# A change to a kernel

A Trainium2 kernel in Tile. Each change is traced through the code before it is run; then its result is given, and at the end why.

## The inputs

From the reference program:

~~~python
D_MODEL = 1024
BATCH = 1
SEQ = 256
DEPTH = 1
N_META = 16
EPS = 1e-6
BLOCK = 128
D_RNN = D_MODEL
RG_BLOCKS = 8
RG_BS = D_RNN // RG_BLOCKS
CONV_W = 4
RG_C = 8.0
MLA_HEADS = 16
Q_LORA = 384
KV_LORA = 256
QK_NOPE = 64
QK_ROPE = 32
V_DIM = 64
ROPE_BASE = 10000.0
PEER_HEADS = 8
PEER_NKEYS = 128
PEER_EXPERTS = PEER_NKEYS * PEER_NKEYS
PEER_QDIM = 256
PEER_TOPK = 16
IN_SIZES = (D_RNN, D_RNN, Q_LORA, KV_LORA, QK_ROPE, D_MODEL, D_MODEL)
IN_SPLITS = tuple(int(s) for s in np.cumsum(IN_SIZES)[:-1])
D_IN = int(sum(IN_SIZES))
DEPTH_2 = 2
N_A_LAYERS = DEPTH_2 // 2
N_B_LAYERS = DEPTH_2 - N_A_LAYERS
HEAD_DIM = 64
SB_HEADS = D_MODEL // HEAD_DIM
SWA_Q_HEADS = D_MODEL // HEAD_DIM
SWA_KV_HEADS = 4
SWA_GROUP = SWA_Q_HEADS // SWA_KV_HEADS
WINDOW = 128
Q_BLOCK = 128
D_FF = 2816
ROPE_THETA = 10000.0
RMS_EPS = 1e-6
FFN_RES_SCALE = 0.5
_drawn_inputs = setup_inputs
def setup_inputs(seed=0):
    out = dict(first_inputs(seed))
    for name, value in second_inputs(seed + 1).items():
        if name != "x":
            out[name + "_2"] = value
    return out
def setup_inputs(seed=0):
    import zlib
    import numpy as np
    out = dict(_drawn_inputs(seed))
    spreads = {}
    factors = {'norm1_g': 3.878,
     'rg_ba': 8.0,
     'rg_bx': 7.241,
     'q_norm_g': 7.607,
     'kv_norm_g': 7.747,
     'final_g': 4.714,
     'ffn1_norm_2': 4.788,
     'mix_norm_2': 3.901,
     'ffn2_norm_2': 5.967,
     'kv_norm_2': 8.0,
     'swa_sinks_2': 53.056,
     'final_norm_2': 8.289}
    for name, (base, spread) in spreads.items():
        noise = np.random.default_rng([zlib.crc32(name.encode()), seed]).standard_normal(out[name].shape)
        drawn = base * np.exp(spread * noise) if base else spread * noise
        out[name] = __import__('jax').numpy.asarray(drawn.astype(out[name].dtype))
    for name, factor in factors.items():
        out[name] = (out[name] * factor).astype(out[name].dtype)
    return out
~~~

## The kernel

This version passes the check below. Parts that the changes do not touch are left out, as marked.

~~~python
from contextlib import ExitStack
import numpy as np
import concourse.bass as bass
import concourse.tile as tile
from concourse import mybir
F32 = mybir.dt.float32
F32R = mybir.dt.float32r
U32 = mybir.dt.uint32
AF = mybir.ActivationFunctionType
OP = mybir.AluOpType
AX = mybir.AxisListType
PSUM = bass.MemoryType.PSUM
D = 1024
KB = 8
NM = 16
S = 256
T = NM + S
EPS = 1e-6
NEG = -1e30
HEADS = 16
FF = 2816
NF = FF // 128
EXP_BLOCKS = 128
NU1 = 66
NU2 = 62
PACE = 1.7
QB = 6
BURST = 1.4
NBURST = 14
NG = S // 4
PV = {}
# ... lines 32 to 37 left out
NPV = _off
CST = {}
_off = 0
for _n, _w in (("ident", 128), ("ones", 128), ("iota", 128), ("half", 2)):
    CST[_n] = (_off, _w)
    _off += _w
NCST = _off
# ... lines 45 to 53 left out
    C2[_n] = (_off, _w)
    _off += _w
NC2 = _off
SHIFT = {'norm2': 192, 'f10': 32, 'mix0': 32, 'f20': 224, 'kvn2': 32, 'f11': 208, 'mix1': 32, 'f21': 80}
class Pool:
    def __init__(self, pool, unit=64):
        self.pool, self.unit = pool, unit
    def tile(self, shape, dt, shift=None, **kw):
        n, o = int(np.prod(shape[1:])), (shift or 0) // 4
        m = -(-(n if shift is None else n + 60) // self.unit) * self.unit
        if m == n:
            return self.pool.tile(list(shape), dt, **kw)
        t = self.pool.tile([shape[0], m], dt, **kw)[:, o:o + n]
        names = "abcde"[:len(shape) - 1]
        sizes = dict(zip(names, shape[1:]))
        return t if len(names) == 1 else t.rearrange(f"p ({' '.join(names)}) -> p {' '.join(names)}", **sizes)
def sbuf(ctx, tc, name, bufs, unit=64):
    return Pool(ctx.enter_context(tc.tile_pool(name=name, bufs=bufs)), unit)
class Slots:
    def __init__(self):
        self.all, self.occ, self.clock = [], {}, 0
    def add(self, ap, until=1 << 30):
        self.all.append([ap, until, self.clock])
    def take(self, j):
        free = [s for s in self.all if j < s[1] and not any(o is s for o in self.occ.values())]
        if not free:
            return None
        s = min(free, key=lambda s: (s[1], s[2]))
        self.occ[j] = s
        return s[0]
    def free(self, j):
        self.clock += 1
        self.occ.pop(j)[2] = self.clock
class Norm:
    def __init__(self, net, pool, h, scale, junk, outs, final=None):
        self.net, self.pool, self.h, self.scale, self.junk = net, pool, h, scale, junk
        self.outs, self.final = outs, final
        self.x = final[0] if final else net.halves(h)
        self.ss = pool.tile([128, 4], F32, name="ss")
        self.s2 = pool.tile([128, 4], F32, name="s2") if final else None
        self.p = None
    def take(self, i, acc):
        nc, tb = self.net.nc, i // 2
# ... lines 97 to 101 left out
        else:
            nc.vector.scalar_tensor_tensor(self.h[:, tb, s], acc, self.scale, self.h[:, tb, s], op0=OP.mult, op1=OP.add)
        if self.final:
            nc.vector.tensor_mul(out=self.x[i], in0=self.h[:, tb, s], in1=self.final[1][i % 2])
        if i < 3:
            self.square(i)
    def square(self, i):
        act = self.net.nc.scalar.activation
        s = slice((i % 2) * 512, (i % 2) * 512 + 512)
        act(self.junk[i], self.h[:, i // 2, s], AF.Square, scale=1.0 / 32, accum_out=self.ss[:, i:i + 1])
        if self.final:
            act(self.junk[i], self.x[i], AF.Square, scale=1.0 / 32, accum_out=self.s2[:, i:i + 1])
    def trans(self, i):
        net, (tb, hf) = self.net, divmod(i, 2)
        if self.p is None:
            bk = [net.ps.tile([128, 512], F32, name="b", tag="b") for _ in range(4)]
            self.p = [bk[k // 2][:, (k % 2) * S:(k % 2 + 1) * S] for k in range(KB)]
        for j in range(4):
            net.nc.tensor.transpose(self.p[4 * hf + j][:, tb * 128:tb * 128 + 128], self.x[i][:, j * 128:j * 128 + 128],
                                    net.ident)
    def finish(self):
        net = self.net
        (hi, lo), gain = self.outs[0]
        for hf in range(2):
            if hf:
                self.trans(3)
                self.square(3)
            for k in range(4 * hf, 4 * hf + 4):
                net.split(hi[:, k, :], lo[:, k, :], self.p[k], gain[:, k:k + 1])
    def more(self):
        for (hi, lo), gain in self.outs[1:]:
            for k in range(KB):
                self.net.split(hi[:, k, :], lo[:, k, :], self.p[k], gain[:, k:k + 1])
    def factor(self):
        net, nc, half = self.net, self.net.nc, self.net.c("half")[:, 0:1]
        self.r = r = self.pool.tile([128, 8], F32, name="r")
        for tb in range(2):
            q, t, r12 = (r[:, 2 * i + tb:2 * i + tb + 1] for i in (0, 1, 3))
            a, b = slice(2 * tb, 2 * tb + 1), slice(2 * tb + 1, 2 * tb + 2)
            if self.final:
                nc.gpsimd.tensor_scalar(q, self.ss[:, a], self.ss[:, b], EPS, op0=OP.add, op1=OP.add)
                nc.gpsimd.tensor_add(out=t, in0=self.s2[:, a], in1=self.s2[:, b])
                nc.gpsimd.tensor_scalar(t, q, EPS, t, op0=OP.mult, op1=OP.add)
                nc.gpsimd.tensor_tensor(out=r12, in0=t, in1=half, op=OP.pow)
            else:
                net.rstd(r12, self.ss[:, a], self.ss[:, b])
        return r[:, 6:8]
    def spread(self, pool):
        net = self.net
        p = net.bank(S)
        for tb in range(2):
            d = net.diag(pool, self.r[:, 6 + tb:7 + tb], tb)
            net.nc.tensor.matmul(p[:, tb * 128:tb * 128 + 128], net.ones, d, start=True, stop=True)
        self.rb = pool.tile([128, S], F32, name="rb", bufs=1)
        net.nc.scalar.activation(self.rb, p, AF.Copy)
        return self.rb
class Net:
    def __init__(self, ctx, tc, A):
        self.tc, self.nc, self.A = tc, tc.nc, A
        self.base = sbuf(ctx, tc, "base", 1)
        self.ps = ctx.enter_context(tc.tile_pool(name="ps", bufs=4, space=PSUM))
        self.plan, self.di, self.si, self.li, self.ci = [], 0, 0, 0, 0
        self.raw, self.hi, self.lo = {}, {}, {}
        self.rs, self.hs, self.ls = Slots(), Slots(), Slots()
        self.places(self.base, 2, 4, 4)
        self.RA, self.SA, self.done = 6, 3, 0
        self.b2 = 1 << 30
        self.cst = self.base.tile([128, NCST], F32, name="cst")
        self.pv = self.base.tile([128, NPV], F32, name="pv")
        self.ident = self.c("ident")
        self.ones = self.c("ones")
    def places(self, pool, nr, nh, nl, until=1 << 30):
        for n, k, sl in (("raw", nr, self.rs), ("whi", nh, self.hs), ("wlo", nl, self.ls)):
            for i in range(k):
                dt = F32 if n == "raw" else F32R
                sl.add(pool.tile([128, 1024], dt, name=f"{n}{i}", bufs=1), until)
    def c(self, n):
        o, w = CST[n]
        return self.cst[:, o:o + w]
    def g(self, n, k=None):
        o, w = PV[n]
        return self.pv[:, o:o + w] if k is None else self.pv[:, o + k:o + k + 1]
# ... lines 184 to 205 left out
    def prefetch(self, i):
        nc = self.nc
        while self.di < min(i + self.RA, len(self.plan)):
            j = self.di
            t = self.rs.take(j)
            if t is None:
                break
            self.raw[j] = t
            nc.sync.dma_start(out=t, in_=self.plan[j])
            self.di += 1
    def losplits(self, n):
        while self.li <= n and self.li < self.si:
            j = self.li
            t = self.ls.take(j)
            if t is None:
                assert j > self.ci
                break
            self.lo[j] = t
            self.nc.vector.tensor_sub(out=t, in0=self.raw.pop(j), in1=self.hi[j].bitcast(F32))
            self.rs.free(j)
            self.li += 1
    def chunk(self):
        i = self.ci
        self.pump(i)
        self.ci += 1
        return self.hi.pop(i), self.lo.pop(i)
    def chunks(self, n):
        i = self.ci
        self.pump(i, 5)
        self.losplits(i + n - 1)
        self.ci += n
        return [(self.hi.pop(j), self.lo.pop(j)) for j in range(i, i + n)]
    def lin_b(self, ps, w, c0, xT, nk, n0, n1):
        self.lin_bs([(ps, w)], c0, xT, nk, n0, n1)
    def lin_bs(self, pairs, c0, xT, nk, n0, n1, ks=None):
        mm = self.nc.tensor.matmul
        xhi, xlo = xT
        for k in ks or range(nk):
            s = slice(c0 + k * 128, c0 + (k + 1) * 128)
            for ps, (whi, wlo) in pairs:
                mm(ps, whi[:, s], xhi[:, k, n0:n1], start=(k == 0), stop=False)
                mm(ps, whi[:, s], xlo[:, k, n0:n1], start=False, stop=False)
                mm(ps, wlo[:, s], xhi[:, k, n0:n1], start=False, stop=(k == nk - 1))
    def row_a(self, acc, w, xT, k, first, last):
        mm = self.nc.tensor.matmul
        whi, wlo = w
        xhi, xlo = xT
        for tb in range(2):
            t = slice(tb * 128, (tb + 1) * 128)
            for h in range(2):
                mm(acc[tb * 2 + h], xhi[:, k, t], whi[:, h * 512:(h + 1) * 512], start=first, stop=False)
            for h in range(2):
                mm(acc[tb * 2 + h], xhi[:, k, t], wlo[:, h * 512:(h + 1) * 512], start=False, stop=False)
            for h in range(2):
                mm(acc[tb * 2 + h], xlo[:, k, t], whi[:, h * 512:(h + 1) * 512], start=False, stop=last)
    def accs(self, n):
        return [self.ps.tile([128, 512], F32, name="acc", tag="acc")[:, :S] for _ in range(n)]
    def acc4(self):
        return [self.ps.tile([128, 512], F32, name="acc", tag="acc") for _ in range(4)]
    def bank(self, n=512, p=128):
        t = self.ps.tile([128, 512], F32, name="b", tag="b")
        return t[:p, :n]
    def split(self, hi, lo, src, scale=None):
        nc = self.nc
        if scale is None:
            nc.scalar.activation(hi, src, AF.Copy)
            nc.vector.tensor_sub(out=lo, in0=src, in1=hi.bitcast(F32))
        else:
            nc.scalar.activation(hi, src, AF.Identity, scale=scale)
            nc.vector.scalar_tensor_tensor(lo, src, scale, hi.bitcast(F32), op0=OP.mult, op1=OP.subtract)
    def tail(self, acc, rows, norm=None):
        mm = self.nc.tensor.matmul
        n = len(rows)
        for i in range(4):
            t = slice((i // 2) * 128, (i // 2) * 128 + 128)
            c = slice((i % 2) * 512, (i % 2) * 512 + 512)
            for j, ((whi, wlo), (xhi, xlo), k) in enumerate(rows):
                mm(acc[i], xhi[:, k, t], whi[:, c], start=False, stop=False)
                mm(acc[i], xhi[:, k, t], wlo[:, c], start=False, stop=False)
                mm(acc[i], xlo[:, k, t], whi[:, c], start=False, stop=j == n - 1)
            if norm:
                norm.take(i, acc[i])
        if norm:
            norm.finish()
    def rstd(self, r, a, b, p=128):
        nc = self.nc
        nc.gpsimd.tensor_scalar(r, a, b, EPS, op0=OP.add, op1=OP.add)
        nc.gpsimd.tensor_tensor(out=r, in0=r, in1=self.c("half")[:p, 0:1], op=OP.pow)
    def diag(self, pool, r, tb):
        d = pool.tile([128, 128], F32, name=f"dg{tb}", bufs=1)
        self.nc.vector.tensor_scalar(d, self.ident, r, None, op0=OP.mult)
        return d
    def residual(self, pool, h, acc, scale, final=None, ahead=False):
# ... lines 299 to 301 left out
        ss = pool.tile([128, 4], F32, name="ss")
        s2 = pool.tile([128, 4], F32, name="s2")
        r = pool.tile([128, 8], F32, name="r")
        dg = []
        for tb in range(2):
# ... lines 307 to 334 left out
    def to_T(self, outs, x, dg, by_k=False):
        nc = self.nc
        bk = [self.ps.tile([128, 512], F32, name=n, tag=n) for n in ("b", "b", "acc", "acc", "acc", "acc")]
        p = [bk[k][:, :S] if k < 6 else bk[k - 2][:, S:2 * S] for k in range(KB)]
        order = [(tb, k) for tb in range(2) for k in range(KB)]
        for tb, k in sorted(order, key=lambda o: o[::-1]) if by_k else order:
            xb = x[2 * tb + k // 4][:, (k % 4) * 128:(k % 4 + 1) * 128]
            nc.tensor.matmul(p[k][:, tb * 128:tb * 128 + 128], xb, dg[tb], start=True, stop=True)
        def out(hi, lo, gain):
            for k in range(KB):
                self.split(hi[:, k, :], lo[:, k, :], p[k], gain[:, k:k + 1])
        (hi, lo), gain = outs[0]
# ... lines 347 to 349 left out
    def halves(h):
        return [h[:, i // 2, (i % 2) * 512:(i % 2) * 512 + 512] for i in range(4)]
    def bcast(self, dst, src, n):
        self.nc.scalar.dma_start(out=dst, in_=bass.AP(tensor=src.tensor, offset=src.offset, ap=[[0, 128], [1, n]]))
    def plan_block1(self):
        A, p = self.A, self.plan
# ... lines 356 to 368 left out
    def block1(self, h, spool):
        nc, tc, A = self.nc, self.tc, self.A
        mm = nc.tensor.matmul
        with ExitStack() as ctx:
# ... lines 373 to 376 left out
            def T8(name, dt=F32, n=T):
                t = big.tile([128, KB, T], dt, name=name, tag="t8")
                return t if n == T else t[:, :, :n]
            def T1(name, shape, dt=F32):
                n = shape[0] * shape[1]
                t = big.tile([128, KB * T], dt, name=name, tag="t8")[:, :n]
                return t.rearrange("p (a b) -> p a b", b=shape[1])
            def W1(n=T):
                return sm.tile([128, T], F32, name="w1", bufs=5)[:, :n]
# ... lines 386 to 392 left out
            c1 = one.tile([128, NC1], F32, name="c1")
# ... lines 394 to 403 left out
            ss = sm.tile([128, 6], F32, name="ss")
            sq = T1("sq", (2, D))
            r = sm.tile([128, 2], F32, name="r")
            rm = sm.tile([16, 1], F32, name="rm")
            dm = sm.tile([16, 16], F32, name="dm")
            g1 = self.g("norm1")
            hs = self.halves(h)
            def sums(i, x, acc, dve):
                c = sq[:x.shape[0], i // 2, (i % 2) * 512:(i % 2) * 512 + 512]
                if dve:
                    nc.vector.scalar_tensor_tensor(c, x, 1.0 / 1024, x, op0=OP.mult, op1=OP.mult, accum_out=acc)
                else:
                    nc.scalar.activation(c, x, AF.Square, scale=1.0 / 32, accum_out=acc)
# ... lines 417 to 437 left out
            krr = one.tile([128, T], F32, name="krr")
            ckvT = (one.tile([128, 2, T], F32R, name="ckvhi"), one.tile([128, 2, T], F32R, name="ckvlo"))
            cqT = (one.tile([128, 3, S], F32R, name="cqhi"), one.tile([128, 3, S], F32R, name="cqlo"))
            CB = ((ckv, 2, 256, T, self.g("kvn"), ckvT, ((0, 128), (128, 128), (256, 16))),
                  (cq, 3, 384, S, self.g("qn"), cqT, ((0, 128), (128, 128))))
            cs = sm.tile([128, 5], F32, name="cs", bufs=1)
            def cnorm1():
                nc.vector.memset(cs, 1.0)
                col = 0
                for src, nb, n, width, gain, dst, tbs in CB:
# ... lines 448 to 452 left out
                    for t0, m in tbs:
                        jk = sm.tile([128, 128], F32, name="cd", bufs=5)
# ... lines 455 to 459 left out
            def cnorm2():
                col, ds = 0, []
                for src, nb, n, width, gain, dst, tbs in CB:
                    for t0, m in tbs:
                        d = sm.tile([128, 128], F32, name="cd", bufs=5)
                        nc.vector.tensor_scalar(d[:m, :m], self.ident[:m, :m], cs[:m, col:col + 1], None, op0=OP.mult)
                        ds.append(d)
                        col += 1
                return ds
            def cnorm2mm(ds):
                ps = []
                for src, nb, n, width, gain, dst, tbs in CB:
                    p = self.bank(width)
                    ps.append(p)
                    for t0, m in tbs:
                        d = ds.pop(0)
                        mm(p[:, t0:t0 + m], self.ones[:m, :], d[:m, :m], start=True, stop=True)
                return ps
            def cnorm3(i, p):
                src, nb, n, width, gain, dst, tbs = CB[i]
                ys = []
                for b in range(nb):
                    ys.append(W1(width))
                    nc.vector.scalar_tensor_tensor(ys[b], src[:, b, :], gain[:, b:b + 1], p, op0=OP.mult, op1=OP.mult)
                    nc.scalar.activation(dst[0][:, b, :], ys[b], AF.Copy)
                return i, ys
            def cnorm4(i, ys):
                hi, lo = CB[i][5]
                for b, y in enumerate(ys):
                    nc.vector.tensor_sub(out=lo[:, b, :], in0=y, in1=hi[:, b, :].bitcast(F32))
# ... lines 490 to 504 left out
            NKT = 4
            kts = [one.tile([128, T], F32, name=f"kt{i}") for i in range(NKT)]
# ... lines 507 to 510 left out
            xrp = [one.tile([128, T + 3], F32, name=f"xrp{i}") for i in range(2)]
# ... lines 512 to 514 left out
            def rgates(c):
                for w, b, dst in ((rga, "ba", rr), (rgx, "bx", iy)):
                    p = self.bank(T)
                    mm(p, w[:, c, :], y[:, c, :], start=True, stop=True)
                    nc.scalar.activation(dst[:, c, :], p, AF.Sigmoid, bias=self.g(b, c))
                nc.gpsimd.tensor_mul(out=iy[:, c, :], in0=iy[:, c, :], in1=y[:, c, :])
# ... lines 521 to 554 left out
            v = one.tile([128, 3, D], F32, name="v")
# ... lines 556 to 567 left out
            c8 = one.tile([128, 16], F32, name="c8")
            with ExitStack() as c2:
                tmp = sbuf(c2, tc, "b1lam", 1, 8)
                e, d, z, z2, q = (tmp.tile([128, 8], F32, name=n) for n in ("le", "ld", "lz", "lz2", "lq"))
# ... lines 572 to 591 left out
            def rnn_exp(c):
                nc.scalar.activation(a[:, c, :], rr[:, c, :], AF.Exp, scale=c8[:, c:c + 1])
                nc.scalar.activation(rr[:, c, :], rr[:, c, :], AF.Tanh, scale=c8[:, 8 + c:9 + c])
                st["d", c] = d = W1()
                nc.gpsimd.tensor_mul(out=d, in0=a[:, c, :], in1=a[:, c, :])
            def rnn_u2(c):
                d = st.pop(("d", c))
                nc.vector.scalar_tensor_tensor(rr[:, c, :], d, 1.0, rr[:, c, :], op0=OP.add, op1=OP.mult)
            def rnn_scan(c):
                u = W1()
                nc.gpsimd.tensor_mul(out=u, in0=rr[:, c, :], in1=iy[:, c, :])
                hs = W1()
                nc.vector.tensor_tensor_scan(hs, a[:, c, :], u, 0.0, op0=OP.mult, op1=OP.add)
                nc.gpsimd.tensor_mul(out=gel[:, c, :], in0=hs[:, NM:], in1=gel[:, c, :])
# ... lines 606 to 608 left out
            RNG = ((0, 0, 144), (1, 144, 416))
            def proj(pr):
# ... lines 611 to 614 left out
                qp = sm.tile([128, 2, S], F32, name="qp")
# ... lines 616 to 619 left out
                p = self.ps.tile([128, 512], F32, name="acc", tag="acc")[:, :T]
# ... lines 621 to 623 left out
            def gate(i):
                p = self.bank(S)
                self.lin_b(p, self.chunk(), 0, n1, KB, NM, T)
                nc.scalar.activation(sg[i // 8][:, i % 8, :], p, AF.Copy)
            def score(hh):
                qp, kt = st.pop(("q", hh)), kts[hh % NKT]
                p = self.ps.tile([128, 512], F32, name="acc", tag="acc")
                mm(p[:, 0:144], qp[:, 0:128], kt[:, 0:144], start=True, stop=True)
                mm(p[:, 144:416], qp[:, 128:256], kt, start=True, stop=True)
                s = sm.tile([128, 416], F32, name="s", bufs=3)
                mx = sm.tile([128, 6], F32, name="mx", bufs=3)
# ... lines 635 to 642 left out
                st["s", hh] = (s, mx)
            def norm(hh):
                s, mx = st["s", hh]
                nc.vector.reciprocal(mx[:, 4:6], mx[:, 4:6])
                for j, c0, c1_ in RNG:
                    nc.vector.tensor_scalar(s[:, c0:c1_], s[:, c0:c1_], mx[:, 4 + j:5 + j], None, op0=OP.mult)
            def transp(hh):
# ... lines 650 to 656 left out
                pt = sm.tile([128, 384], F32, name="pt")
                nc.scalar.activation(pt, p, AF.Copy)
                ptm = sm.tile([16, S], F32, name="ptm")
                nc.vector.tensor_copy(out=ptm, in_=pm)
                st["p", hh] = (pt, ptm)
            def pv(hh):
# ... lines 663 to 665 left out
                if hh % 2 == 0:
                    st["o"] = self.ps.tile([128, 512], F32, name="acc", tag="acc")
# ... lines 668 to 704 left out
            ya = [self.ps.tile([128, 512], F32, name="acc", tag="acc")[:, :S] for _ in range(2)]
# ... lines 706 to 740 left out
    def plan_peer(self):
        A, p = self.A, self.plan
        V = A["peer_v"]
# ... lines 744 to 759 left out
    def peer(self, h, dg, spool):
        nc, tc, A = self.nc, self.tc, self.A
        mm = nc.tensor.matmul
        with ExitStack() as ctx:
            one = sbuf(ctx, tc, "p1", 1)
            wctx = ctx.enter_context(ExitStack())
            ring = one.tile([128, EXP_BLOCKS, S], F32, name="ring")
            work = sbuf(wctx, tc, "p2", 1).tile([128, 2560], F32, name="work")
            top = ring[:, 112:, :].rearrange("p a b -> p (a b)")
            used = [0, 0]
            def carve(shape, dt=F32, src=0):
                n = int(np.prod(shape))
                t = (top, work)[src][:, used[src]:used[src] + n]
                used[src] += n
                assert used[src] <= (4096, 2560)[src]
                t = t if dt == F32 else t.bitcast(dt)
                names = "abcde"[:len(shape)]
                return t.rearrange(f"p ({' '.join(names)}) -> p {' '.join(names)}", **dict(zip(names, shape)))
# ... lines 778 to 801 left out
            def query(hd, units):
# ... lines 803 to 819 left out
                units += [unit(hd, s, (0,)), unit(hd, s, (1,))] if hd == 0 else [unit(hd, s, (0, 1))]
            def top16(vals, idx, src, scr):
                nc.vector.max(out=vals[:, 0:8], in_=src)
                nc.vector.max_index(out=idx[:, 0:8], in_max=vals[:, 0:8], in_values=src)
                nc.vector.match_replace(out=scr, in_to_replace=vals[:, 0:8], in_values=src, imm_value=-3e38)
                yield
                nc.vector.max(out=vals[:, 8:16], in_=scr)
                nc.vector.max_index(out=idx[:, 8:16], in_max=vals[:, 8:16], in_values=scr)
                yield
# ... lines 829 to 855 left out
            def ublock(b):
                n = 4 * built[0]
                if b < NU1 + 2:
                    if b % 2 == 0:
                        pair["p"] = self.ps.tile([128, 512], F32, name="b", tag="b")
# ... lines 861 to 875 left out
            def topk_step(n):
                for _ in range(n):
                    if cur[0] is None:
                        if not units:
                            return
                        cur[0] = units.pop(0)
                    if next(cur[0], "end") == "end":
                        cur[0] = None
# ... lines 884 to 914 left out
            for c0, n in ((0, 2), (2, 1)):
                p = self.ps.tile([128, 512], F32, name="acc", tag="acc")
# ... lines 917 to 927 left out
            def onehots(g):
                if g >= NG:
                    return
                t0 = 4 * g
                e, a = et[g % 3], at[g % 2]
                for i in range(4):
                    nc.scalar.activation(e[:, i, :], iota, AF.Abs, bias=rT[:, 1, t0 + i:t0 + i + 1])
                nc.scalar.activation(e, e, AF.Relu, scale=-1.0, bias=1.0)
                for i in range(4):
                    nc.vector.tensor_scalar(a[:, i, :], iota, rT[:, 0, t0 + i:t0 + i + 1], rT[:, 2, t0 + i:t0 + i + 1],
                                            op0=OP.is_equal, op1=OP.mult)
                st[g] = (e, a)
            def group(g, nb):
                t0 = 4 * g
                e, a = st.pop(g)
                p = self.ps.tile([128, 512], F32, name="acc", tag="acc")
                for i in range(4):
                    mm(p[:, i * 128:(i + 1) * 128], e[:, i, :], a[:, i, :], start=True, stop=True)
                pg = p.rearrange("p (t b) -> p b t", b=128)
                onehots(g + 2)
                nc.vector.tensor_mul(out=ring[:, :nb, t0:t0 + 4], in0=pg[:, :nb, :], in1=ring[:, :nb, t0:t0 + 4])
                if nb < EXP_BLOCKS:
                    nc.scalar.activation(ring[:, nb:, t0:t0 + 4], pg[:, nb:, :], AF.Copy)
                built[0] = g + 1
# ... lines 952 to 965 left out
            def coef(b2):
                hi, lo = cT[b2] = cp.tile([128, 2, S], F32R, name="chi"), cp.tile([128, 2, S], F32R, name="clo")
                self.split(hi.rearrange("p a b -> p (a b)"), lo.rearrange("p a b -> p (a b)"),
                           ring[:, 2 * b2:2 * b2 + 2, :].rearrange("p a b -> p (a b)"))
            def room(b, n=4):
                return ring[:, b:b + n, :].rearrange("p a b -> p (a b)")
# ... lines 972 to 1008 left out
    def plan_ffn(self, l, f):
        A, p = self.A, self.plan
        wi, wo = A[f"ffn{f}_in"][l], A[f"ffn{f}_out"][l]
        for j in range(NF):
            p.append(wi[2 * j])
            p.append(wi[2 * j + 1])
            if 2 <= j < NF - 1:
                p.append(wo[(j - 2) * 128:(j - 1) * 128, :])
        for j in range(NF - 3, NF):
            p.append(wo[j * 128:(j + 1) * 128, :])
    def plan_block2(self):
        A, p = self.A, self.plan
        self.b2 = len(p)
        self.plan_ffn(0, 1)
        for k in range(8):
# ... lines 1024 to 1038 left out
            p.append(A["swa_o"][k])
        self.plan_ffn(1, 2)
    def xT(self, pool, tag="x", shift=0):
        return tuple(pool.tile([128, KB, S], F32R, shift=shift, name=tag + n) for n in ("hi", "lo"))
    def ffn(self, sm, xT, n0, norm=None):
        nc = self.nc
        acc = None
        hT = {}
        for j in range(NF):
            if j == 0:
                pg, pu = self.accs(2)
                self.lin_bs(list(zip((pg, pu), self.chunks(2))), 0, xT, KB, 0, S)
                rb = n0.spread(sm)
            else:
                pg, pu = self.bank(S), self.bank(S)
                self.lin_b(pg, self.chunk(), 0, xT, KB, 0, S)
                self.lin_b(pu, self.chunk(), 0, xT, KB, 0, S)
            s = sm.tile([128, S], F32, name="silu")
            nc.vector.tensor_mul(out=s, in0=pg, in1=rb)
            nc.scalar.activation(s, s, AF.Silu)
            nc.vector.tensor_mul(out=pu, in0=pu, in1=rb)
            nc.vector.tensor_mul(out=s, in0=s, in1=pu)
            hi = sm.tile([128, 1, S], F32R, name="fhi", bufs=4)
            lo = sm.tile([128, 1, S], F32R, name="flo", bufs=4)
            self.split(hi[:, 0, :], lo[:, 0, :], s)
            hT[j] = (hi, lo)
            if 2 <= j < NF - 1:
                if j == 2:
                    acc = self.acc4()
                self.row_a(acc, self.chunk(), hT.pop(j - 2), 0, j == 2, False)
        self.tail(acc, [(w, hT.pop(NF - 3 + i), 0) for i, w in enumerate(self.chunks(3))], norm)
        return acc
    def out_proj(self, oT, norm):
        acc = self.acc4()
        for k in range(KB - 3):
            self.row_a(acc, self.chunk(), oT, k, k == 0, False)
            yield
        self.tail(acc, [(w, oT, KB - 3 + i) for i, w in enumerate(self.chunks(3))], norm)
        yield
    def stick(self, pool, sm, xT, cc, n0, norm):
        nc = self.nc
        mm = nc.tensor.matmul
        v = pool.tile([128, 2, D], F32, name="sbv")
        oT = self.xT(pool, "o")
        acc = self.acc4()
        for k in range(KB):
            self.row_a(acc, self.chunk(), xT, k, k == 0, k == KB - 1)
        rb = n0.spread(sm)
# ... lines 1087 to 1089 left out
        smask = cc["smask"][:, None, :].to_broadcast([128, 2, 128])
        def diag(t):
            return t.rearrange("p (a b) -> p a b", b=128)[:, 0:3:2, :]
        NG = 4
        qk, Z, E, LB = {}, {}, {}, {}
        def X(c):
            qk[c] = []
            for n, sc in (("q", 0.125), ("k", 1.0)):
                p = self.bank(S)
                self.lin_b(p, self.chunk(), 0, xT, KB, 0, S)
                t = sm.tile([128, S], F32, name="sb" + n)
                nc.vector.scalar_tensor_tensor(t, p, sc, rb, op0=OP.mult, op1=OP.mult)
                qk[c].append(t)
        def zz(c):
            q, k = qk.pop(c)
            for j in range(2):
                r = slice(j * 64, j * 64 + 64)
                p = self.ps.tile([128, 512], F32, name="acc", tag="acc")[:, :384]
                mm(p[:, 0:256], k[r, 0:128], q[r, :], start=True, stop=True)
                mm(p[:, 256:384], k[r, 128:256], q[r, 128:256], start=True, stop=True)
                e = sm.tile([128, 384], F32, name="e", bufs=3 * NG)
                nc.scalar.activation(e, p, AF.Abs)
                z = sm.tile([128, 384], F32, name="z", bufs=2 * NG)
# ... lines 1113 to 1115 left out
        def logs(g):
            for i in range(g * NG, g * NG + NG):
                e, z = E[i], Z[i]
                nc.scalar.activation(e, e, AF.Ln, bias=1.0)
                lb = sm.tile([128, 384], F32, name="lb", bufs=NG)
                nc.vector.scalar_tensor_tensor(lb, z, 0.0, e, op0=OP.min, op1=OP.subtract)
                nc.vector.tensor_sub(out=z, in0=lb, in1=z)
                nc.gpsimd.tensor_mul(out=diag(z), in0=diag(z), in1=smask)
                LB[i] = lb
        def suffix(g):
            for i in range(g * NG, g * NG + NG):
                z = Z.pop(i)
                p = self.bank(384)
                mm(p, cc["tri"], z, start=True, stop=False)
                mm(p[:, 128:256], self.ones, z[:, 256:384], start=False, stop=True)
                nc.vector.tensor_add(out=LB[i], in0=LB[i], in1=p)
        def weights(g):
            for i in range(g * NG, g * NG + NG):
                nc.scalar.activation(E[i], LB.pop(i), AF.Exp)
                nc.vector.tensor_mul(out=diag(E[i]), in0=diag(E[i]), in1=smask)
        def outs(g):
            for i in range(g * NG, g * NG + NG):
                w = E.pop(i)
                if i % 2 == 0:
                    tag = "acc" if g < n - 2 else "b"
                    po = self.ps.tile([128, 512], F32, name=tag, tag=tag)
                r = slice((i % 2) * 64, (i % 2) * 64 + 64)
                vc = slice(i * 64, i * 64 + 64)
                mm(po[r, :S], v[:, 0, vc], w[:, 0:256], start=True, stop=False)
                mm(po[r, 128:S], v[:, 1, vc], w[:, 256:384], start=False, stop=True)
                if i % 2 == 1:
                    self.split(oT[0][:, i // 2, :], oT[1][:, i // 2, :], po[:, :S])
# ... lines 1148 to 1166 left out
        next(rows)
        outs(n - 2)
        next(rows)
        next(rows)
        suffix(n - 1)
        weights(n - 1)
        next(rows)
        outs(n - 1)
        return next(rows)
    def rope(self, sm, dst, t, cc):
        nc = self.nc
        pp = self.bank(S)
        nc.tensor.matmul(pp, cc["perm"], t, start=True, stop=True)
        nc.gpsimd.tensor_mul(out=dst, in0=t, in1=cc["cos"])
        t2 = sm.tile([128, S], F32, name="rt2")
        nc.vector.tensor_mul(out=t2, in0=pp, in1=cc["sin"])
        nc.vector.tensor_add(out=dst, in0=dst, in1=t2)
    def shared_kv(self, sm, xT, cc, kT, v, n0):
        nc = self.nc
        mm = nc.tensor.matmul
        ts = []
        ps = self.accs(2)
        self.lin_bs(list(zip(ps, self.chunks(2))), 0, xT, KB, 0, S)
        n0.more()
        rb = n0.spread(sm)
        for p in ps:
            t = sm.tile([128, S], F32, name="rt")
            nc.vector.tensor_mul(out=t, in0=p, in1=rb)
            ts.append(t)
        ps = [self.bank(S), self.bank(S)]
        for i in range(2):
            whi, wlo = self.chunk()
            for k in range(4):
                kk = i * 4 + k
                s = slice(k * 256, (k + 1) * 256)
                for tb in range(2):
                    t = slice(tb * 128, (tb + 1) * 128)
                    mm(ps[tb], xT[0][:, kk, t], whi[:, s], start=(kk == 0), stop=False)
                    mm(ps[tb], xT[0][:, kk, t], wlo[:, s], start=False, stop=False)
                    mm(ps[tb], xT[1][:, kk, t], whi[:, s], start=False, stop=(kk == 7))
        for tb in range(2):
            nc.scalar.activation(v[:, tb, :], ps[tb], AF.Copy, scale=n0.r[:, 6 + tb:7 + tb])
        for i in range(2):
            self.rope(sm, kT[:, i, :], ts[i], cc)
    def swa(self, pool, sm, xT, cc, kT, v, sinks, n0, norm):
        nc = self.nc
        mm = nc.tensor.matmul
        oT = self.xT(pool, "o")
        st = {}
        RNG = ((0, 0, 128), (1, 128, 384))
        def X(*cs):
            ps = self.accs(2) if len(cs) == 2 else [self.bank(S)]
            ws = self.chunks(2) if len(cs) == 2 else [self.chunk()]
            self.lin_bs(list(zip(ps, ws)), 0, xT, KB, 0, S)
            if len(cs) == 2:
                n0.spread(sm)
            for c, p in zip(cs, ps):
                st["t", c] = sm.tile([128, S], F32, name="rt")
                nc.vector.scalar_tensor_tensor(st["t", c], p, 0.125, n0.rb, op0=OP.mult, op1=OP.mult)
        def R1(c):
            t = st.pop(("t", c))
            pp = self.bank(S)
            mm(pp, cc["perm"], t, start=True, stop=True)
            q = sm.tile([128, S], F32, name="swq")
            nc.gpsimd.tensor_mul(out=q, in0=t, in1=cc["cos"])
            st["r", c] = (q, pp)
        def R2(c):
            q, pp = st.pop(("r", c))
            t2 = sm.tile([128, S], F32, name="rt2")
            nc.vector.tensor_mul(out=t2, in0=pp, in1=cc["sin"])
            nc.vector.tensor_add(out=q, in0=q, in1=t2)
            st["q", c] = q
        def score(i):
# ... lines 1240 to 1245 left out
            p = self.ps.tile([128, 512], F32, name=tag, tag=tag)
            mm(p[:, 0:128], q[r, 0:128], kT[r, c // 4, 0:128], start=True, stop=True)
            mm(p[:, 128:384], q[r, 128:256], kT[r, c // 4, :], start=True, stop=True)
            s = sm.tile([128, 384], F32, name="z", bufs=8)
            mx = sm.tile([128, 8], F32, name="swmx", bufs=6)
# ... lines 1251 to 1260 left out
        def weights(i):
            s, mx = st["s", i]
            nc.vector.tensor_add(out=mx[:, 4:6], in0=mx[:, 4:6], in1=mx[:, 6:8])
            nc.vector.reciprocal(mx[:, 4:6], mx[:, 4:6])
            for j, c0, c1 in RNG:
                nc.vector.tensor_scalar(s[:, c0:c1], s[:, c0:c1], mx[:, 4 + j:5 + j], None, op0=OP.mult)
        def transp(i):
            s, mx = st.pop(("s", i))
            p = self.bank(384)
            for j in range(3):
                nc.tensor.transpose(p[:, j * 128:(j + 1) * 128], s[:, j * 128:(j + 1) * 128], self.ident)
            pt = sm.tile([128, 384], F32, name="e", bufs=12)
            nc.scalar.activation(pt, p, AF.Copy)
            st["p", i] = pt
        def pv(c):
            tag = "acc" if c < KB - 3 else "b"
            po = self.ps.tile([128, 512], F32, name=tag, tag=tag)
            for half in range(2):
                grp = 2 * (c // 4) + half
                pt = st.pop(("p", 2 * c + half))
                vc = slice(grp * 64, grp * 64 + 64)
                o = po[half * 64:half * 64 + 64, :S]
                mm(o, v[:, 0, vc], pt[:, 0:256], start=True, stop=False)
                mm(o[:, 128:256], v[:, 1, vc], pt[:, 256:384], start=False, stop=True)
            self.split(oT[0][:, c, :], oT[1][:, c, :], po[:, :S])
        rows = self.out_proj(oT, norm)
        FILL = {KB - 1: (1, 1), KB: (1, 1), KB + 1: (1, 0)}
# ... lines 1288 to 1316 left out
    def block2(self, h, out, xT, n0):
        nc, tc, A = self.nc, self.tc, self.A
        with ExitStack() as ctx:
# ... lines 1320 to 1324 left out
            hg = one.tile([128, 2, D], F32, name="hg")
            gain = one.tile([128, D], F32, name="gain")
            c2 = one.tile([128, NC2], F32, name="c2")
            nc.gpsimd.dma_start(out=c2, in_=A["c2"])
            cc = {n: c2[:, o:o + w] for n, (o, w) in C2.items()}
            sinks = one.tile([128, HEADS], F32, name="sinks")
            self.bcast(sinks, A["sinks"], HEADS)
            kT = one.tile([128, 2, S], F32, name="swk")
            v = one.tile([128, 2, 256], F32, name="swv")
            junk = self.halves(hg)
            def norm(scale, *gains):
                outs = [(self.xT((self.xs, pool)[i], "xo"[i], SHIFT[g]), self.g(g)) for i, g in enumerate(gains)]
                n = Norm(self, sm, h, scale, junk, outs)
                return [o[0] for o in outs], n
            (x1,), n1 = norm(0.5, "mix0")
            self.ffn(sm, xT, n0, n1)
            n1.factor()
            (x2,), n2 = norm(1.0, "f20")
            self.stick(pool, sm, x1, cc, n1, n2)
            n2.factor()
            (x3, xF), n3 = norm(0.5, "kvn2", "f11")
            self.ffn(sm, x2, n2, n3)
            n3.factor()
            self.shared_kv(sm, x3, cc, kT, v, n3)
            (x4,), n4 = norm(0.5, "mix1")
            self.ffn(sm, xF, n3, n4)
            n4.factor()
            (x5,), n5 = norm(1.0, "f21")
            self.swa(pool, sm, x4, cc, kT, v, sinks, n4, n5)
            n5.factor()
            self.bcast(gain, A["final_norm"], D)
            acc = self.ffn(sm, x5, n5)
            ss = sm.tile([128, 4], F32, name="ss")
            y = sm.tile([128, 2], F32, name="r")
# ... lines 1359 to 1371 left out
def build(ctx, tc, A):
    net = Net(ctx, tc, A)
    net.plan_block1()
    net.plan_peer()
    net.plan_block2()
    ctx.enter_context(tc.manual_schedule())
    hh = sbuf(ctx, tc, "hres", 1)
    h = hh.tile([128, 2, D], F32, name="h")
    sp = sbuf(ctx, tc, "stats", 2)
    dg = net.block1(h, sp)
    net.xs = sbuf(ctx, tc, "xs", 1)
    net.block2(h, A["out"], *net.peer(h, dg, sp))
def _blk(w):
    k, n = w.shape
    return np.ascontiguousarray(w.reshape(k // 128, 128, n // 128, 128).transpose(2, 1, 0, 3).reshape(n // 128, 128, k))
def _cols(v):
    return np.asarray(v).reshape(-1, 128).T
def layouts(I):
    f = np.float32
    I = {k: np.asarray(v) for k, v in I.items()}
    L = {}
# ... lines 1393 to 1436 left out
    cst = dict(ident=np.eye(128, dtype=f), ones=np.ones((128, 128), f), iota=np.tile(np.arange(128, dtype=f), (128, 1)),
# ... lines 1438 to 1454 left out
    c2 = dict(tri=(i[:, None] > i[None, :]).astype(f), smask=(i[:, None] < i[None, :]).astype(f), perm=perm,
              cos=np.tile(cos, (4, 1)), sin=np.tile(np.concatenate([-sin, sin]), (2, 1)),
# ... lines 1457 to 1459 left out
def kernel(**inputs):
# ... lines 1461 to 1464 left out
    A = {n: nc.dram_tensor(n, a.shape, mybir.dt.from_np(a.dtype), kind="ExternalInput").ap() for n, a in arrays.items()}
    A["G"] = nc.dram_tensor("coef", (128 * 128 * S, 1), F32, kind="Internal").ap()
    A["out"] = nc.dram_tensor("out", (S, D), F32, kind="ExternalOutput").ap()
# ... lines 1468 to 1473 left out
~~~

## The check

Each version is built for the chip and then run in the instruction-level simulator with its race detector on. The run must end, and the outputs must be finite and agree with the reference within bounds. A version can fail by a data race, a semaphore race, a deadlock, NaN or inf, wrong values, a read of memory that it has not written, or a refusal by the build. The simulator fills memory that was never written with NaN and refuses most reads of bytes that still belong to an earlier tile. Tile gives a tile its slot at its first write; tiles of one tag take their slots in the order in which the code first writes them, while other ready work may be reordered; a deadlock over slots is found when the kernel is built.

## Change 1, to the kernel above

~~~diff
--- before.py
+++ after.py
@@ -54,7 +54,7 @@
     C2[_n] = (_off, _w)
     _off += _w
 NC2 = _off
-SHIFT = {'norm2': 192, 'f10': 32, 'mix0': 32, 'f20': 224, 'kvn2': 32, 'f11': 208, 'mix1': 32, 'f21': 80}
+SHIFT = {'norm2': 192, 'f10': 16, 'mix0': 32, 'f20': 16, 'kvn2': 32, 'f11': 16, 'mix1': 32, 'f21': 16}
 class Pool:
     def __init__(self, pool, unit=64):
         self.pool, self.unit = pool, unit
@@ -69,6 +69,11 @@
         return t if len(names) == 1 else t.rearrange(f"p ({' '.join(names)}) -> p {' '.join(names)}", **sizes)
 def sbuf(ctx, tc, name, bufs, unit=64):
     return Pool(ctx.enter_context(tc.tile_pool(name=name, bufs=bufs)), unit)
+class Both(tuple):
+    def __new__(cls, t):
+        b = super().__new__(cls, (t[:, :, :S], t[:, :, S:]))
+        b.both = t
+        return b
 class Slots:
     def __init__(self):
         self.all, self.occ, self.clock = [], {}, 0
@@ -121,17 +126,22 @@
                                     net.ident)
     def finish(self):
         net = self.net
-        (hi, lo), gain = self.outs[0]
         for hf in range(2):
             if hf:
                 self.trans(3)
                 self.square(3)
-            for k in range(4 * hf, 4 * hf + 4):
-                net.split(hi[:, k, :], lo[:, k, :], self.p[k], gain[:, k:k + 1])
+            self.splits(self.outs[0], 4 * hf, 4 * hf + 4)
     def more(self):
-        for (hi, lo), gain in self.outs[1:]:
-            for k in range(KB):
-                self.net.split(hi[:, k, :], lo[:, k, :], self.p[k], gain[:, k:k + 1])
+        for o in self.outs[1:]:
+            self.splits(o, 0, KB)
+    def splits(self, out, k0, k1):
+        nc, ((hi, lo), gain) = self.net.nc, out
+        for k in range(k0, k1, 2):
+            for j in (k, k + 1):
+                nc.scalar.activation(hi[:, j, :], self.p[j], AF.Identity, scale=gain[:, j:j + 1])
+            for j in (k, k + 1):
+                nc.vector.scalar_tensor_tensor(lo[:, j, :], self.p[j], gain[:, j:j + 1], hi[:, j, :].bitcast(F32),
+                                               op0=OP.mult, op1=OP.subtract)
     def factor(self):
         net, nc, half = self.net, self.net.nc, self.net.c("half")[:, 0:1]
         self.r = r = self.pool.tile([128, 8], F32, name="r")
@@ -145,13 +155,12 @@
                 nc.gpsimd.tensor_tensor(out=r12, in0=t, in1=half, op=OP.pow)
             else:
                 net.rstd(r12, self.ss[:, a], self.ss[:, b])
-        return r[:, 6:8]
+        self.dg = [net.diag(self.pool, r[:, 6 + tb:7 + tb], tb) for tb in range(2)]
     def spread(self, pool):
         net = self.net
-        p = net.bank(S)
+        p = net.accs(1)[0][:, :S] if len(self.outs) > 1 else net.bank(S)
         for tb in range(2):
-            d = net.diag(pool, self.r[:, 6 + tb:7 + tb], tb)
-            net.nc.tensor.matmul(p[:, tb * 128:tb * 128 + 128], net.ones, d, start=True, stop=True)
+            net.nc.tensor.matmul(p[:, tb * 128:tb * 128 + 128], net.ones, self.dg[tb], start=True, stop=True)
         self.rb = pool.tile([128, S], F32, name="rb", bufs=1)
         net.nc.scalar.activation(self.rb, p, AF.Copy)
         return self.rb
@@ -237,6 +246,16 @@
         return [(self.hi.pop(j), self.lo.pop(j)) for j in range(i, i + n)]
     def lin_b(self, ps, w, c0, xT, nk, n0, n1):
         self.lin_bs([(ps, w)], c0, xT, nk, n0, n1)
+    def lin_2(self, pairs, x2, nk):
+        mm = self.nc.tensor.matmul
+        for k in range(nk):
+            s = slice(k * 128, (k + 1) * 128)
+            for ps, (whi, wlo) in pairs:
+                mm(ps, whi[:, s], x2.both[:, k], start=(k == 0), stop=False)
+                mm(ps[:, :S], wlo[:, s], x2[0][:, k, :], start=False, stop=(k == nk - 1))
+    def fold(self, dst, ps):
+        self.nc.scalar.activation(dst, ps[:, S:], AF.Copy)
+        self.nc.vector.tensor_add(out=dst, in0=ps[:, :S], in1=dst)
     def lin_bs(self, pairs, c0, xT, nk, n0, n1, ks=None):
         mm = self.nc.tensor.matmul
         xhi, xlo = xT
@@ -259,7 +278,7 @@
             for h in range(2):
                 mm(acc[tb * 2 + h], xlo[:, k, t], whi[:, h * 512:(h + 1) * 512], start=False, stop=last)
     def accs(self, n):
-        return [self.ps.tile([128, 512], F32, name="acc", tag="acc")[:, :S] for _ in range(n)]
+        return [self.ps.tile([128, 512], F32, name="acc", tag="acc") for _ in range(n)]
     def acc4(self):
         return [self.ps.tile([128, 512], F32, name="acc", tag="acc") for _ in range(4)]
     def bank(self, n=512, p=128):
@@ -276,6 +295,8 @@
     def tail(self, acc, rows, norm=None):
         mm = self.nc.tensor.matmul
         n = len(rows)
+        if norm:
+            self.losplits(self.si - 1)
         for i in range(4):
             t = slice((i // 2) * 128, (i // 2) * 128 + 128)
             c = slice((i % 2) * 512, (i % 2) * 512 + 512)
@@ -1039,25 +1060,29 @@
             p.append(A["swa_o"][k])
         self.plan_ffn(1, 2)
     def xT(self, pool, tag="x", shift=0):
-        return tuple(pool.tile([128, KB, S], F32R, shift=shift, name=tag + n) for n in ("hi", "lo"))
+        return Both(pool.tile([128, KB, 2 * S], F32R, shift=shift, name=tag))
     def ffn(self, sm, xT, n0, norm=None):
         nc = self.nc
         acc = None
         hT = {}
         for j in range(NF):
+            s = sm.tile([128, S], F32, name="silu")
+            su = sm.tile([128, S], F32, name="up")
             if j == 0:
                 pg, pu = self.accs(2)
-                self.lin_bs(list(zip((pg, pu), self.chunks(2))), 0, xT, KB, 0, S)
+                self.lin_2(list(zip((pg, pu), self.chunks(2))), xT, KB)
                 rb = n0.spread(sm)
+                self.fold(s, pg)
             else:
-                pg, pu = self.bank(S), self.bank(S)
-                self.lin_b(pg, self.chunk(), 0, xT, KB, 0, S)
-                self.lin_b(pu, self.chunk(), 0, xT, KB, 0, S)
-            s = sm.tile([128, S], F32, name="silu")
-            nc.vector.tensor_mul(out=s, in0=pg, in1=rb)
+                pg, pu = self.bank(), self.bank()
+                self.lin_2([(pg, self.chunk())], xT, KB)
+                self.fold(s, pg)
+                self.lin_2([(pu, self.chunk())], xT, KB)
+            nc.vector.tensor_mul(out=s, in0=s, in1=rb)
             nc.scalar.activation(s, s, AF.Silu)
-            nc.vector.tensor_mul(out=pu, in0=pu, in1=rb)
-            nc.vector.tensor_mul(out=s, in0=s, in1=pu)
+            self.fold(su, pu)
+            nc.vector.tensor_mul(out=su, in0=su, in1=rb)
+            nc.vector.tensor_mul(out=s, in0=s, in1=su)
             hi = sm.tile([128, 1, S], F32R, name="fhi", bufs=4)
             lo = sm.tile([128, 1, S], F32R, name="flo", bufs=4)
             self.split(hi[:, 0, :], lo[:, 0, :], s)
@@ -1185,14 +1210,14 @@
         nc = self.nc
         mm = nc.tensor.matmul
         ts = []
-        ps = self.accs(2)
+        ps = [p[:, :S] for p in self.accs(2)]
         self.lin_bs(list(zip(ps, self.chunks(2))), 0, xT, KB, 0, S)
-        n0.more()
         rb = n0.spread(sm)
         for p in ps:
             t = sm.tile([128, S], F32, name="rt")
             nc.vector.tensor_mul(out=t, in0=p, in1=rb)
             ts.append(t)
+        n0.more()
         ps = [self.bank(S), self.bank(S)]
         for i in range(2):
             whi, wlo = self.chunk()
@@ -1215,7 +1240,7 @@
         st = {}
         RNG = ((0, 0, 128), (1, 128, 384))
         def X(*cs):
-            ps = self.accs(2) if len(cs) == 2 else [self.bank(S)]
+            ps = [p[:, :S] for p in self.accs(2)] if len(cs) == 2 else [self.bank(S)]
             ws = self.chunks(2) if len(cs) == 2 else [self.chunk()]
             self.lin_bs(list(zip(ps, ws)), 0, xT, KB, 0, S)
             if len(cs) == 2:
@@ -1328,7 +1353,8 @@
             nc.gpsimd.dma_start(out=c2, in_=A["c2"])
             cc = {n: c2[:, o:o + w] for n, (o, w) in C2.items()}
             sinks = one.tile([128, HEADS], F32, name="sinks")
-            self.bcast(sinks, A["sinks"], HEADS)
+            src = A["sinks"]
+            nc.gpsimd.dma_start(out=sinks, in_=bass.AP(tensor=src.tensor, offset=src.offset, ap=[[0, 128], [1, HEADS]]))
             kT = one.tile([128, 2, S], F32, name="swk")
             v = one.tile([128, 2, 256], F32, name="swv")
             junk = self.halves(hg)
~~~

### Trace

1. The hunks, in order.
- `SHIFT`: `f10`, `f20`, `f11`, `f21` become 16 bytes, an offset of 4 fp32 elements.
- `Both`: two views, `[:, :, :S]` and `[:, :, S:]`, of one tile.
- `finish`, `more`, `splits`: the split is issued in pairs, two ScalarE then two VectorE reads of `self.p`, tag "b".
- `factor` builds `self.dg` (tags `dg0`, `dg1`, bufs=1) and returns nothing. `spread` uses them, and takes an "acc" tile when there are two outs.
- `lin_2`, `fold`: a 512-column matmul plus a 256-column one, then a ScalarE copy and a VectorE add out of PSUM.
- `accs` returns whole `[128, 512]` banks.
- `tail` calls `losplits(self.si - 1)` first.
- `xT`: one tile `[128, KB, 2*S]` float32r named `tag`.
- `ffn`: `lin_2`, `fold`, new tag "up".
- `shared_kv`: slices `accs`, moves `n0.more()` after `spread` and the two multiplies.
- `swa.X`: slices `accs`.
- `sinks`: the broadcast moves to the GpSimd queue.

2. `xT` and `SHIFT`. Here n = 8·512 = 4096 and m = ceil(4156/64)·64 = 4160, whatever the shift. With o = 4 the view ends at 4100, and with shift 192, o = 48, it ends at 4144. Both lie inside the tile. The old pair took 2·2112 = 4224 elements, so these tiles shrink by 256 bytes. Is a 16-byte start legal? The Trainium skill, SBUF — State Buffer, asks for a start at a multiple of the element size, which is 4 bytes. Any further rule for a float32r moving operand: the Trainium skill does not say. `mix0`, `kvn2`, `mix1` feed stationary operands in `row_a` and keep 32. Rows lie 2048 bytes apart, so that alignment holds for every k.

3. Tag names. `oT` is now tag "o", and `xF` is tag "o" from the same `pool`. Before, both shared "ohi" and "olo". The order is stick's `oT` (last read in its `tail`), then `xF` (written in `more`, last read in the third `ffn`), then swa's `oT`. Each is dead before the next is written, so one slot is enough. With hi and lo in one tile, tag "x" is released at the last `lin_2` (j = 21), and the next "x" is first written in `finish`, after `tail`. The pool depths in `block2` are left out.

4. `lin_2` values. Let W = whi, L = wlo. For k = 0, `mm(ps, whi, x2.both[:, 0], start=True)` clears the bank's bits and writes all 512 columns: W·xhi in 0..255 and W·xlo in 256..511. Then `mm(ps[:, :S], wlo, x2[0][:, 0, :], start=False)` adds L·xhi where the bits are set. For k = 1..7 both matmuls add. The output is 512 fp32, exactly one bank, and `both[:, k]` is a contiguous `[128, 512]` operand. `pg` and `pu` are two live tiles in separate banks, so one `start` cannot clear the other's bits. `stop` is set only on the last narrow matmul, and the Trainium skill, PSUM — Partial Sum Buffer, states that the last flag has no observable effect and that the bits stay set. `fold` sums the halves into the same three products as `lin_bs`.

5. `fold` operands. ScalarE writes `dst` from `ps[:, S:]`. The VectorE add has one PSUM input and one SBUF input, both at partition 0, and reads `dst`. That read orders it after the copy, so the two engines never overlap on that bank. `s` and `su` are each written by the copy before any read. Gate·rb goes into Silu, up·rb is multiplied in, matching the old arithmetic. "up" adds 1 KiB per slot. The total cannot be formed from the printed lines.

6. `splits`. `p[j]` and `p[j+1]` with j even share bank `bk[j // 2]`. The order is ACT j, ACT j+1, DVE j, DVE j+1. Could DVE j read the bank while ACT j+1 does? DVE j depends on `hi[:, j]` by data, and Tile serializes same-bank accesses of two engines within one tensor. Both views belong to one tile, so DVE j waits for ACT j+1 as well. The ranges (0,4), (4,8), (0,8) are even and cover every k.

7. PSUM slots in `ffn`, four per tag. At j = 0, `pg` and `pu` take two "acc" slots. The previous `acc4` was released by `take`. For a single-out norm `spread` takes a "b" slot, and `finish` has already read all four `bk`. In the third `ffn`, `n3` has two outs, so `spread` takes a third "acc" slot: 3 of 4. All three are read out at j = 0, before `acc4` at j = 2. At j = 1, 10 and 21 two "b" tiles are written and folded in the same trip. In `tail` the norm takes four "b" slots after the last fold. No cycle arises.

8. `shared_kv`. `n3` holds all four "b" banks until `more` has read them. `spread` now comes before `more`. Does it need a "b" slot? `len(self.outs) > 1` sends it to `accs(1)`, the third "acc" slot beside the two of `ps`. `more` then reads `self.p` and frees the banks before `ps = [self.bank(S), self.bank(S)]`. The TensorE matmuls of that pair wait only on ScalarE and VectorE work that needs nothing later from TensorE. `xF` is written in `more`, before the third `ffn`. That condition on `outs` removes the deadlock.

9. `dg` lifetime. `factor` writes `dg0` and `dg1` on VectorE after the GpSimd `rstd`, reading `r[:, 6 + tb]`, which it has just written. `n3.dg` is read twice: in `shared_kv` and at j = 0 of the third `ffn`. `n4.factor()` comes after both. For n1, n2, n4 and n5 one `spread` lies between consecutive `factor` calls, so bufs=1 suffices. `ss` columns 0..3 are written by `take` and `finish` before `factor`. The norm that `peer` returns has a `final` branch that also reaches the new line. Its pool, its `factor` call and any use of the old return value are left out of `peer`.

10. `losplits(self.si - 1)` in `tail`. `chunks(3)` has already advanced `ci`. The call takes a free lo slot for chunks from `li` on, which are all at `ci` or above. If no slot is free and `li == ci`, `assert j > self.ci` would fail. Whether that can occur depends on `pump`, which is left out, and on the `places` calls, not all of which are printed. The three tail chunks stay in `occ` unless freed, so `take` skips them. Each subtraction reads `raw` and `hi[j]` with j < `si`, after their writers in program order, and Tile orders the reuse of the slot.

11. `accs` callers. The printed ones are `ffn`, `shared_kv`, `swa.X` and `spread`, and all are adapted. `block1` builds its `ya` directly. The `sinks` DMA is fp32 to fp32 with the same pattern. Its source repeats, which the Trainium skill, DMA: Bandwidth & Descriptors, allows. It follows the `c2` load on GpSimd with no shared bytes, and its readers in `swa` wait on it through Tile.

12. Weighing. No printed line gives a certain fault. The riskiest new access is `spread` ahead of `more` while four "b" banks are held, and `net.accs(1)[0][:, :S] if len(self.outs) > 1` closes it. Next is the partial accumulation in `lin_2`, closed by the whole-bank `start=(k == 0)` write. What stays possible is a build refusal from the assertion in `losplits`, from SBUF space for "up" and `dg`, or from an unseen use of `xT` or `factor` in `peer`. The forecast is a pass.

Verdict before the run: it passes the check (chance of passing: 66 in 100).

### Result

The version passed the check. It also gave the right result on a Trainium2 chip.

## Why change 1 passed

A near version deadlocked:

~~~text
DeadlockException: Deadlock detected!
Tile b_15468 (needed by I-15469, InstMatmult from kernel.py::163) is waiting for a slot of tag 'b' (without tag= or offset=, a tile's tag is its name) of pool 'ps' (bufs=4); all of that tag's slots are held by b_15341, b_15342, b_15343, b_15344.
If the tiles on a line above must be live at the same time, raise bufs= for their tag or give some of them another tag.
  line 1494, in kernel: with tile.TileContext(nc) as tc:
~~~

From that version to this one:

~~~diff
--- before.py
+++ after.py
@@ -159,5 +159,5 @@
     def spread(self, pool):
         net = self.net
-        p = net.bank(S)
+        p = net.accs(1)[0][:, :S] if len(self.outs) > 1 else net.bank(S)
         for tb in range(2):
             net.nc.tensor.matmul(p[:, tb * 128:tb * 128 + 128], net.ones, self.dg[tb], start=True, stop=True)
~~~

The tightest place is `shared_kv`, where the change puts `rb = n0.spread(sm)` ahead of `n0.more()`. `Norm.trans` takes four tiles of tag "b", `bk`, and the pool `ps` has `bufs=4`. For `n3`, built with the two outs "kvn2" and "f11", those four stay live until `more` has read `self.p`. In the kernel above `n0.more()` came first, so the banks were free when `spread` called `net.bank(S)`.

The rule comes from the code and the message: a tile gets its slot at its first write, and a slot returns only after its holder's last access, read or write. With `p = net.bank(S)` the matmul in `spread` needs a fifth "b" slot. The message shows it: b_15468, needed by I-15469, an InstMatmult, waits while b_15341 to b_15344 hold all four. Line 163 in the message is the matmul in `spread`. The four consecutive numbers fit `bk`, which one line of `trans` makes, and the repair acts only on a norm with more than one out, which among the printed norms is `n3`. Their last readers in `splits` are issued on ScalarE and VectorE behind the copy into `rb` and the multiplies by `rb`, which need that matmul. Tile found the cycle while building, so no program existed.

`p = net.accs(1)[0][:, :S] if len(self.outs) > 1 else net.bank(S)` breaks it. `ps` holds two "acc" slots, `spread` takes the third of four, and `more` then frees the "b" banks. The version passed in the simulator and was right on the chip.

The trace in hindsight. The forecast was right. Step 8 decided it: it counted four "b" banks held until `more` and followed `len(self.outs) > 1` to the third "acc" slot. Step 2 is false in one clause: of `mix0`, `kvn2` and `mix1`, only `mix0` feeds `row_a`. `kvn2` is stationary in the matmuls written out in `shared_kv` and moving in `lin_bs`, and in the printed lines `mix1` is only a moving operand of `lin_bs` in `swa`. This did not bear on the result. The counts recompute: m = 4160, ends at 4100 and 4144, 2·2112 = 4224, 256 bytes saved. Steps 3, 9 and 10 rested on left-out lines (pool depths in `block2`, `peer`, `pump`), and step 5 could not form the SBUF total. The result settles these: the build found space, the assertion in `losplits` held, and `peer` works with the new `xT` and `factor`. The chip run settles step 2's doubt about the 16-byte float32r start for this kernel.

To carry over. When a change moves an allocation ahead of the last reader of tiles with the same tag, count the live tiles of that tag against `bufs` at the new first write. Then check whether the holders' readers are issued behind work that needs the new tile.
